# A change to a kernel

A Trainium2 kernel in raw Bass. Each change is traced through the code before it is run; then its result is given, and at the end why.

## The inputs

From the reference program:

~~~python
D_MODEL = 1024
BATCH = 1
SEQ = 512
DEPTH = 1
GRID_W = 64
CTX_LEN = 256
SSD_HEADS = 8
SSD_HEAD_DIM = 64
SSD_INNER = SSD_HEADS * SSD_HEAD_DIM
SSD_STATE = 64
SSD_GROUPS = 2
SSD_CONV = 5
SSD_XBC = SSD_INNER + 2 * SSD_GROUPS * SSD_STATE
SSD_COLS = SSD_INNER + SSD_XBC + 2 * SSD_HEADS
HG_HEADS = 4
HG_DK = 128
HG_DV = 128
HG_INNER = HG_HEADS * HG_DV
HG_COLS = 5 * HG_INNER
D_MIX = SSD_INNER + HG_INNER
IN_COLS = SSD_COLS + HG_COLS
CHUNK = 64
N_EXPERTS = 32
TOP_K = 4
D_FF = D_MODEL
SWIGLU_ALPHA = 1.702
SWIGLU_LIMIT = 7.0
MOE_BLOCK = 128
EPS = 1e-6
kernel_name = 'hybrid_ssd_hgrn2_moe_diffusion_block'
_drawn_inputs = setup_inputs
def setup_inputs(seed: int = 0) -> dict:
    key = jax.random.key(seed)
    ks = jax.random.split(key, 26)
    f32 = jnp.float32
    nrm = lambda k, shape, s: jax.random.normal(k, shape, f32) * s
    dt0 = jnp.exp(jax.random.uniform(ks[10], (DEPTH, 2, SSD_HEADS), f32, math.log(1e-3), math.log(1e-1)))
    return {
        'x': nrm(ks[0], (BATCH, SEQ, D_MODEL), 1.0),
        'c': nrm(ks[1], (BATCH, D_MODEL), 1.0),
        'ctx': nrm(ks[2], (BATCH, CTX_LEN, D_MODEL), 1.0),
        'c_ctx': nrm(ks[3], (D_MODEL,), 1.0),
        'ada_w': nrm(ks[4], (DEPTH, D_MODEL, 6 * D_MODEL), 0.5 * D_MODEL ** -0.5),
        'ada_b': nrm(ks[5], (DEPTH, 6 * D_MODEL), 0.02),
        'mix_pre_norm': 1.0 + nrm(ks[6], (DEPTH, D_MODEL), 0.02),
        'mix_post_norm': 1.0 + nrm(ks[7], (DEPTH, D_MODEL), 0.02),
        'w_in': nrm(ks[8], (DEPTH, D_MODEL, IN_COLS), D_MODEL ** -0.5),
        'w_out': nrm(ks[9], (DEPTH, D_MIX, D_MODEL), D_MIX ** -0.5),
        'ssd_conv_w': nrm(ks[11], (DEPTH, SSD_CONV, SSD_XBC), SSD_CONV ** -0.5),
        'ssd_conv_b': nrm(ks[12], (DEPTH, SSD_XBC), 0.02),
        'ssd_dt_bias': dt0 + jnp.log(-jnp.expm1(-dt0)),
        'ssd_a_log': jnp.log(jax.random.uniform(ks[13], (DEPTH, 2, SSD_HEADS), f32, 1.0, 16.0)),
        'ssd_d': 1.0 + nrm(ks[14], (DEPTH, SSD_HEADS), 0.1),
        'ssd_norm': 1.0 + nrm(ks[15], (DEPTH, SSD_INNER), 0.02),
        'hg_lb': 1.0 + nrm(ks[16], (DEPTH + 1, 2, HG_INNER), 0.1),
        'hg_norm': 1.0 + nrm(ks[17], (DEPTH, HG_INNER), 0.02),
        'ffn_pre_norm': 1.0 + nrm(ks[18], (DEPTH, D_MODEL), 0.02),
        'ffn_post_norm': 1.0 + nrm(ks[19], (DEPTH, D_MODEL), 0.02),
        'router_w': nrm(ks[20], (DEPTH, D_MODEL, N_EXPERTS), D_MODEL ** -0.5),
        'router_b': nrm(ks[21], (DEPTH, N_EXPERTS), 0.01),
        'moe_w1': nrm(ks[22], (DEPTH, N_EXPERTS, D_MODEL, 2 * D_FF), D_MODEL ** -0.5),
        'moe_b1': nrm(ks[23], (DEPTH, N_EXPERTS, 2 * D_FF), 0.02),
        'moe_w2': nrm(ks[24], (DEPTH, N_EXPERTS, D_FF, D_MODEL), D_FF ** -0.5),
        'moe_b2': nrm(ks[25], (DEPTH, N_EXPERTS, D_MODEL), 0.02),
    }
def setup_inputs(seed=0):
    import zlib
    import numpy as np
    out = dict(_drawn_inputs(seed))
    spreads = {}
    factors = {'ctx': 5.511,
     'c_ctx': 6.275,
     'mix_pre_norm': 2.938,
     'mix_post_norm': 3.113,
     'ssd_conv_b': 3.393,
     'ssd_norm': 4.904,
     'hg_lb': 8.0,
     'hg_norm': 5.884,
     'ffn_post_norm': 25.707,
     'router_b': 4.283,
     'moe_b1': 8.0,
     'moe_b2': 8.0,
     'ssd_d': 2.751}
    for name, (base, spread) in spreads.items():
        noise = np.random.default_rng([zlib.crc32(name.encode()), seed]).standard_normal(out[name].shape)
        drawn = base * np.exp(spread * noise) if base else spread * noise
        out[name] = __import__('jax').numpy.asarray(drawn.astype(out[name].dtype))
    for name, factor in factors.items():
        out[name] = (out[name] * factor).astype(out[name].dtype)
    return out
~~~

## The kernel

This version passes the check below. Parts that the changes do not touch are left out, as marked.

~~~python
from contextlib import ExitStack
import numpy as np
import concourse.bass as bass
from concourse import mybir
F32 = mybir.dt.float32
BF16 = mybir.dt.bfloat16
F16 = mybir.dt.float16
U32 = mybir.dt.uint32
ALU = mybir.AluOpType
ACT = mybir.ActivationFunctionType
AX = mybir.AxisListType.X
P = 128
D = 1024
KD = D // P
SEQ, CTX = 512, 256
GRID_W = 64
ROWS = SEQ // GRID_W
NL, NCX = SEQ // P, CTX // P
NT = NL + NCX
# ... lines 20 to 134 left out
def program(nc, x, ctx_in, cols, rows, w_ada, w_in, w_out, w_rt, w1, w2, bb, cf_in, cu_in, rc_in, out):
    with ExitStack() as es:
# ... lines 137 to 158 left out
        dts = sb("dts", [P, 5, NT, 16])
# ... lines 160 to 182 left out
        lac = at(CXR0, 2048, "p (d c n) -> p d c n", d=2, c=NCX)
        kc = at(CXR0 + 2048, 2048, "p (d c n) -> p d c n", d=2, c=NCX)
        cv = at(CXR0, 6 * CW, "p (m n) -> p m n", m=6)
        qT = at(QV0, 2048, "p (h t) -> p h t", h=HH)
        vv = at(QV0 + 2048, 3072, "p (c n) -> p c n", c=NT)
# ... lines 188 to 195 left out
        xt = at(S0, 6144, "p (b n) -> p b n", b=NT)
# ... lines 197 to 201 left out
        dtT = at(T0 + 3072, NT * P)
# ... lines 203 to 206 left out
        xs = at(S0, 3072, "p (t n) -> p t n", t=NT)
        Bt = at(S0 + 3072, 768, "p (t n) -> p t n", t=NT)
# ... lines 209 to 312 left out
        STEPS = [(0, 0), (0, 1), (1, 0), (1, 1)] + [s for t in range(NL - 1) for s in ((0, NCX + t), (1, NT - 1 - t))]
# ... lines 314 to 323 left out
        def _(sp):
# ... lines 325 to 351 left out
            for b in range(NT // 2):
# ... lines 353 to 358 left out
            sp.wait_ge(sem("x_turned"), 2 * NT)
# ... lines 360 to 464 left out
                nc.sync.dma_start(out[c * P:(c + 1) * P, :], fo[:, c]).then_inc(sem("out_done"), 16)
            sp.wait_ge(sem("out_done"), 16 * NL)
        @block.tensor
        def _(pe):
            mm = nc.tensor.matmul
            tp = nc.tensor.transpose
            def unit(u):
                name, j = u
                i = AT[group(u)]
                if i < 4:
                    pe.wait_ge(sem(f"ada_in{i}"), 16)
                else:
                    pe.wait_ge(sem(f"w_in{ROOM[group(u)]}"), 16 * ROUND[group(u)])
                if name.startswith("out"):
                    pe.wait_ge(sem("mix_read"), NL + j + 1)
                if name.startswith("out") and j:
                    pe.wait_ge(sem("x1_ready"), j)
                elif FREED[u] >= 0:
                    pe.wait_ge(sem("unit_read"), FREED[u] + 1)
                if name == "ada":
                    l = j % 4
                    b = ps[BANK[u]]
                    w = adaw[:, l] if j < 4 else Wk[ROOM[u]]
                    for k in range(2):
                        for g in range(4):
                            last = mm(b[32 * g:32 * g + 32, :], sc[:, 2 * l + k, :], w[:, k, g * 512:(g + 1) * 512],
                                      start=2 * l + k == 0, stop=2 * l + k == KD - 1)
                    last.then_inc(sem("unit_done"), 1)
                    return
                if u == ("dt", 0):
                    pe.wait_ge(sem("hn_mod"), 1)
                w, b = W[ROOM[group(u)]], ps[BANK[u]]
                if name == "dt":
                    for k in range(KD):
                        g = slice(32 * (k // 2), 32 * (k // 2) + 32)
                        mm(b[g, :], w[:, k, 240:272], hN[:, k, :], start=k % 2 == 0, stop=k % 2 == 1)
                        last = mm(ps[6][g, 0:CTX], w[:, k, 240:272], hT[:, k, 0:CTX], start=k % 2 == 0, stop=k % 2 == 1)
                    last.then_inc(sem("unit_done"), 1)
                    return
                if name == "ds":
                    pe.wait_ge(sem("unit_read"), NU["dt", 0] + 1)
                    for t in range(NT):
                        last = mm(b[:, t * 16:(t + 1) * 16], dtT[:, t * P:(t + 1) * P], quad[:, 16:32], start=True, stop=True)
                    last.then_inc(sem("unit_done"), 1)
                    return
                for k in range(KD):
                    if u == ("q", 0):
                        pe.wait_ge(sem("h_mod"), k + 1)
                    if name in ("ff", "fb", "v", "g"):
                        a = CTX + j * P if j < NL else (j - NL) * P
                        lhs = hT[:, k, a:a + P]
                        o, rhs = b, w[:, k, :]
                    elif name == "z":
                        o, lhs, rhs = b, hN[:, k, j * P:(j + 1) * P], w[:, k, :]
                    elif name == "q":
                        o, lhs, rhs = b, w[:, k, j * P:(j + 1) * P], hT[:, k, CTX:CTX + SEQ]
                    elif name in ("xl", "bl", "cl"):
                        a = dict(x=j * P, b=0, c=P)[name[0]]
                        o, lhs, rhs = b, w[:, k, a:a + P], hN[:, k, :]
                    elif name in ("xc", "bc"):
                        a = dict(x=j * P, b=0)[name[0]]
                        o, lhs, rhs = b[:, 0:CTX], w[:, k, a:a + P], hT[:, k, 0:CTX]
                    else:
                        o, lhs, rhs = b, mixT[:, k, j * P:(j + 1) * P], w[:, k, :]
                    last = mm(o, lhs, rhs, start=k == 0, stop=k == KD - 1)
                last.then_inc(sem("unit_done"), 1)
            def ada_turn():
                pe.wait_ge(sem("unit_read"), 4)
                for m in range(4):
                    last = tp(ps[3][:, m * P:(m + 1) * P], arow[:, m * P:(m + 1) * P], ident)
                last.then_inc(sem("arow_turned"), 1)
            pe.wait_ge(sem("consts_in"), 32)
            def turn_x(t):
                pe.wait_ge(sem("x_normed"), t + 1)
                for h in range(2):
                    n = 2 * t + h
                    if n >= 2:
                        pe.wait_ge(sem("h_read"), n - 1)
                    if n - 2 >= 2 * NCX:
                        pe.wait_ge(sem("hp_read"), n - 1 - 2 * NCX)
# ... lines 545 to 554 stand in the diff
                unit(u)
            lv = 0
            def sums(c):
                pe.wait_ge(sem("la_ready"), c + 1)
                if c:
                    pe.wait_ge(sem("hu_read"), HSUM[c])
                for d in range(2):
                    for h in range(HH):
                        sl = slice(h * HD, (h + 1) * HD)
                        last = mm(ps[3 + d][:, sl], la[:, d, c, sl], (le, ge)[d], start=True, stop=True)
                    last.then_inc(sem("g_done"), 1)
            sums(0)
            for c in range(NL):
                if c:
                    pe.wait_ge(sem("level_read"), 8 * c)
                for d in range(2):
                    for h in range(HH):
                        last = tp(ps[5 + d][:, h * P:(h + 1) * P], kk[:, d, c, h * HD:(h + 1) * HD], ident)
                    last.then_inc(sem("kt_done"), 1)
                pe.wait_ge(sem("kt_read"), 2 * (c + 1))
                for L in range(8):
                    pe.wait_ge(sem("level_ready"), lv + 1)
                    if lv >= 2:
                        pe.wait_ge(sem("level_read"), lv - 1)
                    for h in range(HH):
                        rhs = EE[:, lv % 2, 0, h, :] if L < 7 else qT[:, h, c * P:(c + 1) * P]
                        last = mm(ps[5 + lv % 2][:, h * P:(h + 1) * P], EE[:, lv % 2, 1, h, :], rhs, start=True, stop=True)
                    last.then_inc(sem("level_done"), 1)
                    lv += 1
                    if L == 0:
                        pe.wait_ge(sem("g_copied"), 2 * (c + 1))
                        pe.wait_ge(sem("g_read"), 2 * (c + 1))
                        for d in HDIRS[c]:
                            mm(ps[3 + d], (gt, lt)[d], la[:, d, c, :], start=True, stop=True).then_inc(sem("hd_done"), 1)
                    if (c, L) in FILL:
                        unit(FILL[c, L])
                    if L == 3:
                        pe.wait_ge(sem("unit_read"), NU["v", c] + 1)
                        pe.wait_ge(sem("hkw"), HSUM[c + 1])
                        for d in HDIRS[c]:
                            for h in range(HH):
                                sl = slice(h * HD, (h + 1) * HD)
                                last = mm(ps[3 + d][:, sl], tk[:, d, sl], vv[:, c, sl], start=True, stop=True)
                            last.then_inc(sem("hu_done"), 1)
                    if L == 5 and c + 1 < NL:
                        sums(c + 1)
                pe.wait_ge(sem("level_read"), lv)
                if c:
                    pe.wait_ge(sem("ho_read"), c)
                for h in range(HH):
                    sl = slice(h * HD, (h + 1) * HD)
                    last = mm(ps[7][:, sl], scr[:, h, :], vv[:, c, sl], start=True, stop=True)
                last.then_inc(sem("ho_done"), 1)
            pe.wait_ge(sem("la_ready"), NL + 1)
            pe.wait_ge(sem("hu_read"), HSUM[NL])
            back = list(BACK1)
            n = HSUM[NL]
            for d in range(2):
                for t in range(NCX):
                    pe.wait_ge(sem("hd_exp"), n)
                    far = 1 - t if t == d else None
                    last = mm(ps[3], (gt, lt)[d], lac[:, d, t, :], start=True, stop=far is None)
                    if far is not None:
                        last = mm(ps[3], ones, lac[:, d, far, :], start=False, stop=True)
                    last.then_inc(sem("hd_done"), 1)
                    n += 1
                    unit(back.pop(0))
                pe.wait_ge(sem("hkw"), n)
                for h in range(HH):
                    sl = slice(h * HD, (h + 1) * HD)
                    for t in range(NCX):
                        last = mm(ps[4 + d][:, sl], kc[:, d, t, sl], vv[:, NL + t, sl], start=t == 0, stop=t == NCX - 1)
                last.then_inc(sem("hctx_done"), 1)
            unit(back.pop(0))
            pe.wait_ge(sem("o_sum"), 1)
            pe.wait_ge(sem("ho_read"), NL)
            pe.wait_ge(sem("unit_read"), NU["ds", 0] + 1)
            for c in range(NL):
                if c >= 2:
                    pe.wait_ge(sem("o_sum"), c)
# ... lines 635 to 644 left out
            for d in range(2):
# ... lines 646 to 648 left out
                mm(ps[7][:, 256 + 32 * d:288 + 32 * d].rearrange("p (c n) -> p c n", n=8), (le, ge)[d], LG[:, NCX:, sl],
                   start=True, stop=True)
            mm(ps[7][:, 128:192].rearrange("p (c n) -> p c n", n=16), ones, LG[:, NCX:, :], start=True, stop=True)\
              .then_inc(sem("sdec_done"), 1)
            pe.wait_ge(sem("cv_ready"), 6)
            for t in range(NT):
                o = CX0 + t * P if t < NCX else (t - NCX) * P
# ... lines 656 to 675 left out
            pe.wait_ge(sem("xs_read"), NT)
# ... lines 677 to 699 left out
            def decays(m):
# ... lines 701 to 704 left out
                for d in range(2):
                    mm(ps[4 + d].rearrange("p (h t) -> p h t", h=HH), nidb, (gtb, ltb)[d].unsqueeze(1).to_broadcast([P, HH, P]),
                       start=True, stop=False)
                    for h in range(4):
                        a = 8 * d + 4 * g + h
                        last = mm(ps[4 + d][:, h * P:(h + 1) * P], LG[:, NCX + c, a:a + 1].to_broadcast([P, P]), (le, ge)[d],
# ... lines 711 to 715 left out
            def scores(m):
# ... lines 717 to 725 left out
                for h in range(4 * g, 4 * g + 4):
                    hs = slice(h * 64, (h + 1) * 64)
                    last = mm(ps[6][:, hs], ES[:, g, 0, h % 4, :], xs[:, NCX + c, hs], start=True, stop=True)
# ... lines 729 to 1076 left out
                pe.wait_ge(sem("act_ready"), n(4, 4))
                if more:
                    pe.wait_ge(sem("idx_ready"), n(2, 4))
                turn_act(7, 2)
                pe.wait_ge(sem("aT_ready"), n(4, 4))
                for s in range(2, 4):
                    if s % 2 == 0:
                        landed(8 + s // 2, n(32, 32))
                    down_light(s)
            for i in range(N_HEAVY):
                n = pair(i)
                do_heavy(n, SMALLS[i], i + 1 == N_HEAVY, i == 0)
                if SMALLS[i]:
                    do_small(n, rselS if SMALLS[i + 1] else rselL)
                else:
                    do_light(n)
            with pe.Fori(0, mids) as i:
                n = pair(i, N_HEAVY)
                do_mid(n)
                do_light(n)
            n = pair(mids, N_HEAVY)
            do_mid(n, False)
            do_light(n, False)
            pe.wait_ge(sem("gates_ready"), 2)
            pe.wait_ge(sem("placed_kept"), 1)
            pe.wait_ge(sem("y_ready"), n(2, 3))
            for c in range(NL):
                mm(ps[4 + c], picked[64:128, c * P:(c + 1) * P], yv[64:128, 0:512], start=True, stop=True).then_inc(sem("last_added"), 1)
                mm(ps[c], picked[0:64, c * P:(c + 1) * P], yv[0:64, 0:512], start=True, stop=False)
                pe.wait_ge(sem(f"fin_in{c}"), 16)
                for k in range(TOPK):
                    last = mm(ps[c], dg[:, c, k, :], fin[c][:, k, 0:512], start=False, stop=k == TOPK - 1)
                last.then_inc(sem("rows_summed"), 1)
        @block.scalar
        def _(act):
            A = nc.scalar.activation
            done = chained(act)
            act.wait_ge(sem("consts_in"), 32)
            act.wait_ge(sem("mod_ready"), 1)
            A(sc[:, :, 0:2], colv[:, CC["c"]].rearrange("p (k s) -> p k s", s=2), ACT.Silu).then_inc(sem("sc_ready"), 1)
            def read(u):
                name, j = u
                act.wait_ge(sem("unit_done"), NU[u] + 1)
                b = ps[BANK[u]]
                if name == "ada":
                    if j % 4 != 3:
                        if NU[u]:
                            act.wait_ge(sem("unit_read"), NU[u])
                        act.sem_inc(sem("unit_read"), 1)
                        return
                    if j > 3:
                        act.wait_ge(sem("arow_turned"), 1)
                    if j > 7:
                        act.wait_ge(sem("ada_out"), 16 * 4)
                    i = A(arow[:], b, ACT.Copy)
                elif name in ("ff", "fb"):
                    d = int(name == "fb")
                    i = A(kk[:, d, j, :] if j < NL else kc[:, d, j - NL, :], b, ACT.Sigmoid)
                elif name == "q":
                    i = A(qT[:, j, :], b, ACT.Silu)
                elif name == "v":
                    i = A(vv[:, j, :], b, ACT.Copy)
                elif name in ("xl", "bl", "cl", "xc", "bc"):
                    m = dict(x=j, b=4, c=5)[name[0]]
                    if CONVS.index(m) >= 2:
                        act.wait_ge(sem("conv_done"), CONVS.index(m) - 1)
                    else:
                        act.wait_ge(sem("raw_zeroed"), 1)
                    i = A(raw[:, m % 2, 2:2 + SEQ], b, ACT.Copy) if name[1] == "l" else \
                        A(raw[:, m % 2, 6 + SEQ:6 + SEQ + CTX], b[:, 0:CTX], ACT.Copy)
                elif name == "dt":
                    A(dtT[:, CTX:NT * P], b, ACT.Copy)
                    i = A(dtT[:, 0:CTX], ps[6][:, 0:CTX], ACT.Copy)
                elif name == "ds":
                    i = A(dts[:, 0].rearrange("p t n -> p (t n)"), b[:, 0:NT * 16], ACT.Copy)
                elif name == "g":
                    i = A(gg[:, j, :], b, ACT.Silu)
                else:
                    i = A(zz[:, j, :], b, ACT.Silu)
                i.then_inc(sem("unit_read"), 1)
# ... lines 1157 to 1162 stand in the diff
                for h in range(2):
                    n, c = 2 * t + h, t - NCX
                    act.wait_ge(sem("h_read"), n + 1)
                    to = hT[:, 4 * h:4 * h + 4, CTX:CTX + SEQ].rearrange("p k (g r) -> p k r g", r=ROWS)
                    src = ps[5 + n % 2].rearrange("p (k r g) -> p k r g", k=4, r=2)
                    for r in range(2):
# ... lines 1169 to 1180 stand in the diff
            act.wait_ge(sem("h_read"), 2 * NT)
            for k in range(KD):
                last = A(hN[:, k, :], hN[:, k, :], ACT.Identity, bias=mcol[:, k, 0:1], scale=Am[:, k, 0:1])
            last.then_inc(sem("hn_mod"), 1)
            act.wait_ge(sem("mod_ready"), 3)
            A(lbr.rearrange("p d n -> p (d n)"), lbraw[:, 0:1024], ACT.Sigmoid).then_inc(sem("sc_ready"), 1)
            for u in HEAD:
                read(u)
            def log_decay(c):
                act.wait_ge(sem("f_ready"), 2 * (c + 1))
                A(la[:, :, c, :], la[:, :, c, :], ACT.Ln).then_inc(sem("la_ready"), 1)
            def sums(c):
                if c:
                    act.wait_ge(sem("e_sub"), 7 * c)
                for d in range(2):
                    act.wait_ge(sem("g_done"), 2 * c + d + 1)
                    A(Gs[:, d].rearrange("p h t -> p (h t)"), ps[3 + d], ACT.Copy).then_inc(sem("g_copied"), 1)
            def level(c, L):
                act.wait_ge(sem("e_sub"), 7 * c + L + 1)
                e = EE[:, (8 * c + L) % 2].rearrange("p w h t -> p (w h t)")
                A(e, e, ACT.Exp).then_inc(sem("e_exp"), 1)
            log_decay(0)
            act.wait_ge(sem("bias_stored"), 48)
            sums(0)
            level(0, 0)
            for c in range(NL):
                if c:
                    act.wait_ge(sem("hu_done"), HSUM[c])
                for d in range(2):
                    A(eG[:, d].rearrange("p h t -> p (h t)"), ps[3 + d], ACT.Exp).then_inc(sem("g_read"), 1)
                for L in range(8):
                    if L + 1 < 7:
                        level(c, L + 1)
                    for f in range(7):
                        if (c, f) in FILL and FREAD[f] == L:
                            read(FILL[c, f])
                    if L == 2:
                        act.wait_ge(sem("heq"), 2 * (c + 1))
                        for d in HDIRS[c]:
                            act.wait_ge(sem("hd_done"), HSUM[c] + HDIRS[c].index(d) + 1)
                            A(tk[:, d, :], ps[3 + d], ACT.Exp).then_inc(sem("hd_exp"), 1)
                    if L == 3 and c + 1 < NL:
                        log_decay(c + 1)
                    if L == 4:
                        for d in HDIRS[c]:
                            act.wait_ge(sem("hu_done"), HSUM[c] + HDIRS[c].index(d) + 1)
                            A(kk[:, d, c, :], ps[3 + d], ACT.Copy).then_inc(sem("hu_read"), 1)
                if c + 1 < NL:
                    sums(c + 1)
                    level(c + 1, 0)
                act.wait_ge(sem("ho_done"), c + 1)
                A(vv[:, c, :], ps[7], ACT.Copy).then_inc(sem("ho_read"), 1)
            act.wait_ge(sem("f_ready"), 2 * NT)
            A(lac, lac, ACT.Ln).then_inc(sem("la_ready"), 1)
            back = list(BACK1)
            n = HSUM[NL]
            for m in range(2 * NCX):
                if m >= 2:
                    act.wait_ge(sem("hkw"), n - 1)
                act.wait_ge(sem("hd_done"), n + 1)
                A(tk[:, n % 2, :], ps[3], ACT.Exp).then_inc(sem("hd_exp"), 1)
                n += 1
                read(back.pop(0))
            t3 = dts[:, 3]
            act.wait_ge(sem("dt_ready"), 1)
            done(A(t3, t3, ACT.Exp, scale=-1.0), "dt_log")
            done(A(t3, t3, ACT.Ln, bias=1.0), "dt_log")
            A(eal[:], row["alog"], ACT.Exp).then_inc(sem("dt_log"), 1)
            def smooth(j):
                act.wait_ge(sem("conv_done"), j + 1)
                A(cv[:, CONVS[j]], cv[:, CONVS[j]], ACT.Silu).then_inc(sem("cv_ready"), 1)
            for m in range(4):
                while back[0] != ("xl", m):
                    read(back.pop(0))
                read(back.pop(0))
                read(back.pop(0))
                smooth(m)
            read(back.pop(0))
            smooth(4)
            smooth(5)
# ... lines 1261 to 1295 left out
            def square_rows(c):
# ... lines 1297 to 1301 left out
                act.wait_ge(sem("r_ms"), NT + 2 * c + 1)
# ... lines 1303 to 1305 left out
                act.wait_ge(sem("r_ms"), NT + 2 * c + 2)
# ... lines 1307 to 1383 left out
                gate_light(n(4, 3))
                keep_light(0, n(4, 3))
                if more:
                    act.wait_ge(sem("xg_turned"), n(3, 4))
                    spread_heavy(0)
                gate_light(n(4, 4))
                if not more:
                    A(ss[:, 2, 7:8], ones[:, 0:1], ACT.Sqrt)
                keep_light(1, n(4, 4))
                if more:
                    act.wait_ge(sem("xg_turned"), n(3, 5))
                    spread_heavy(1)
                act.wait_ge(sem("down"), n(8, 8))
                act.wait_ge(sem("heavy_moved"), n(1, 2))
                A(yv[:, 0:512], ps[4], ACT.Copy).then_inc(sem("y_ready"), 1)
            def do_small(n):
                gate_light(n(4, 4), 2)
                act.wait_ge(sem("act_turned"), n(4, 5))
                A(aTL[:, :, 0:SMALL].rearrange("p (g j) t -> p g j t", g=4),
                  ps[6][:, 0:256].rearrange("p (j g t) -> p g j t", j=2, g=4), ACT.Copy).then_inc(sem("aT_ready"), 2)
                for h in range(2):
                    act.wait_ge(sem("xg_turned"), n(3, 4 + h))
                    spread_heavy(h)
                act.wait_ge(sem("down"), n(8, 8))
                act.wait_ge(sem("heavy_moved"), n(1, 2))
                A(yv[:, 0:256], ps[4][:, 0:256], ACT.Copy).then_inc(sem("y_ready"), 1)
            for i in range(N_HEAVY):
                n = pair(i)
                for hf in range(2):
                    gate_heavy(n(4, hf + 1))
                    keep_heavy(hf, n(4, hf + 1))
                see_light(n)
                keep_y(n)
                if SMALLS[i]:
                    do_small(n)
                else:
                    do_light(n)
            with act.Fori(0, mids) as i:
                n = pair(i, N_HEAVY)
                gate_light(n(4, 1))
                see_light(n)
                keep_mid(n(4, 1))
                gate_heavy(n(4, 2))
                keep_rest(n(4, 2))
                keep_y(n, 768)
                do_light(n)
            n = pair(mids, N_HEAVY)
            gate_light(n(4, 1))
            see_light(n)
            keep_mid(n(4, 1))
            gate_heavy(n(4, 2))
            keep_rest(n(4, 2))
            act.wait_ge(sem("placed_turned"), 1)
            A(picked, ps[3], ACT.Copy).then_inc(sem("placed_kept"), 1)
            keep_y(n, 768)
            do_light(n, False)
            for c in range(NL):
                act.wait_ge(sem("f_sum"), c + 1)
                A(junk3[:, 512:D], fo[:, c, 512:D], ACT.Square, accum_out=ss[:, 0, 4 + c:5 + c])
                act.wait_ge(sem("rows_summed"), NL + c + 2)
                done(A(junk3[:, 0:512], ps[c], ACT.Square, accum_out=ss[:, 0, c:c + 1]), "r_sq")
                act.wait_ge(sem("r_ms"), NT + 2 * NL + c + 1)
                A(ss[:, 2, c:c + 1], ss[:, 1, c:c + 1], ACT.Sqrt, scale=1.0 / D).then_inc(sem("r_rt"), 1)
        @block.vector
        def _(v):
            tt, ts, stt, cp = nc.vector.tensor_tensor, nc.vector.tensor_scalar, nc.vector.scalar_tensor_tensor, nc.vector.tensor_copy
            done = chained(v)
            def mean(s, col, width, count):
                v.wait_ge(sem(f"{s}_sq"), count)
                done(ts(ss[:, 1, col], ss[:, 0, col], 1.0 / width, EPS, ALU.mult, ALU.add), f"{s}_ms")
                v.wait_ge(sem(f"{s}_rt"), count)
                done(nc.vector.reciprocal(ss[:, 1, col], ss[:, 2, col]), "v_chain")
            done(v.memset(sc[:], 0.0), "mod_ready")
            v.memset(ones3[:], 1.0)
            def norm_x(t):
                mean("r", slice(t, t + 1), D, t + 1)
                done(ts(xt[:, t, :], xt[:, t, :], ss[:, 1, t:t + 1], None, ALU.mult), "x_normed")
            def store_x(t):
                for h in range(2):
                    v.wait_ge(sem("x_turned"), 2 * t + h + 1)
# ... lines 1464 to 1474 stand in the diff
                    colv[:, CC["adb"]][:, 0:16].rearrange("p (g m) -> p g m", g=4).unsqueeze(3).to_broadcast([P, 4, 4, 2]), ALU.add), "v_chain")
            v.wait_ge(sem("consts_in"), 32)
            done(stt(Am[:], mcol[:, 8:16, :], 1.0, heads(colv[:, CC["mpre"]], 2), ALU.add, ALU.mult), "mod_ready")
            v.wait_ge(sem("hp_read"), 2 * NL)
            for k in range(KD):
                for s, o in ((1, hT[:, k, 0:CTX]), (0, hT[:, k, CTX:CTX + SEQ])):
                    last = ts(o, o, Am[:, k, s:s + 1], mcol[:, k, s:s + 1], ALU.mult, ALU.add)
                last.then_inc(sem("h_mod"), 1)
            v.wait_ge(sem("rows_in"), 16)
            done(tt(lbraw[:, 0:1024], lbraw[:, 0:1024], lbraw[:, 1024:2048], ALU.subtract), "mod_ready")
            v.wait_ge(sem("sc_ready"), 2)
            done(ts(oml, lbr, -1.0, 1.0, ALU.mult, ALU.add), "v_chain")
            def split_bias(n):
                b, r = bsrc[0:NE, :], n // 2
                if n == 0:
                    v.wait_ge(sem("bias_src"), 16)
                if n % 2 == 0:
                    done(cp(bparts[0:NE, r, :], b), "bias_split")
                else:
                    done(tt(b, b, bparts[0:NE, r, :], ALU.subtract), "bias_split")
            for n in range(5):
                split_bias(n)
            def forget(u):
                d, j = int(u[0] == "fb"), u[1]
                v.wait_ge(sem("unit_read"), NU[u] + 1)
                kd, ld = (kk[:, d, j], la[:, d, j]) if j < NL else (kc[:, d, j - NL], lac[:, d, j - NL])
                done(tt(ld, kd, oml[:, d], ALU.mult), "v_chain")
                done(tt(ld, ld, lbr[:, d], ALU.add), "v_chain")
                done(ts(kd, ld, -1.0, 1.0, ALU.mult, ALU.add), "f_ready")
            for u in HEAD:
                if u[0] == "q":
                    v.wait_ge(sem("unit_read"), NU[u] + 1)
                    done(ts(qT[:, u[1]], qT[:, u[1]], HD ** -0.5, None, ALU.mult), "v_chain")
                else:
                    forget(u)
            v.wait_ge(sem("post_in"), 32)
            done(nc.vector.tensor_reduce(quad[:], ident.rearrange("p (g j) -> p j g", g=4), AX, ALU.add), "v_chain")
            lv = 0
            def conv(m):
                cw, cb = colv[:, CC["cw"]], colv[:, CC["cb"]]
                r = raw[:, m % 2]
                done(ts(cv[:, m, :], r[:, 0:CW], cw[:, 5 * m:5 * m + 1], cb[:, m:m + 1], ALU.mult, ALU.add), "v_chain")
                for k in range(1, TAPS):
                    done(stt(cv[:, m, :], r[:, k:k + CW], cw[:, 5 * m + k:5 * m + k + 1], cv[:, m, :], ALU.mult, ALU.add),
                         "conv_done" if k == TAPS - 1 else "v_chain")
            for c in range(NL):
                cs = slice(c * P, (c + 1) * P)
                def halves(t, s):
                    w = t.rearrange("p h (b w s) -> p (h b) w s", w=2, s=s)
                    return w[:, :, 0, :], w[:, :, 1, :]
                def subtract(L, lv):
                    s = LEVELS[L]
                    if lv >= 2:
                        v.wait_ge(sem("level_done"), lv - 1)
                    gfl, gfr = halves(Gs[:, 0], s)
                    gbl, gbr = halves(Gs[:, 1], s)
                    ql, qr = halves(EE[:, lv % 2, 0], s)
                    kl, kr = halves(EE[:, lv % 2, 1], s)
                    sh = list(gfl.shape)
                    mf, mb = gfl[:, :, s - 1:s].to_broadcast(sh), gbr[:, :, 0:1].to_broadcast(sh)
                    tt(qr, gfr, mf, ALU.subtract)
                    tt(ql, gbl, mb, ALU.subtract)
                    tt(kl, mf, gfl, ALU.subtract)
                    tt(kr, mb, gbr, ALU.subtract).then_inc(sem("e_sub"), 1)
                def multiply(L, lv):
                    s = LEVELS[L]
                    v.wait_ge(sem("e_exp"), 7 * c + L + 1)
                    kl, kr = halves(EE[:, lv % 2, 1], s)
                    fl, _ = halves(kT[:, 0], s)
                    _, br = halves(kT[:, 1], s)
                    tt(EE[:, lv % 2, 0], EE[:, lv % 2, 0], qT[:, :, cs], ALU.mult)
                    tt(kl, kl, fl, ALU.mult)
                    tt(kr, kr, br, ALU.mult).then_inc(sem("level_ready"), 1)
                def keep(L, lv):
                    v.wait_ge(sem("level_done"), lv + 1)
                    src = ps[5 + lv % 2].rearrange("p (h t) -> p h t", h=HH)
                    if L == 0:
                        ins = cp(scr, src)
                    else:
                        ins = nc.vector.copy_predicated(scr, cu[:, L - 1, :].unsqueeze(1).to_broadcast([P, HH, P]), src)
# ... lines 1555 to 1595 left out
            for d in range(2):
                for t in range(NCX):
# ... lines 1598 to 1602 left out
            done(tt(r0, r0, row["dtb"].unsqueeze(1).to_broadcast([P, NT, 16]), ALU.add), "v_chain")
# ... lines 1604 to 1619 left out
            for j, m in enumerate(CONVS):
                v.wait_ge(sem("unit_read"), NU[{4: ("bc", 0), 5: ("cl", 0)}.get(m, ("xc", m))] + 1)
                conv(m)
                if j == 1:
                    v.wait_ge(sem("dt_log"), 3)
                    done(tt(dt_, dt_, t3, ALU.add), "dt_ready")
                    done(stt(lg_, dt_, -1.0, eal[:].unsqueeze(1).to_broadcast([P, NT, 16]), ALU.mult, ALU.mult), "dt_ready")
                    done(ts(r0, dt_, 1e-37, None, ALU.max), "dt_ready")
            for t in range(NT):
# ... lines 1629 to 1634 left out
            done(tt(tot[:, 1], r0[:, NCX:], tot[:, 1], ALU.subtract), "dt_ready")
# ... lines 1636 to 1667 left out
            for n, (d, t) in enumerate(STEPS):
# ... lines 1669 to 1675 left out
                else:
                    c = t - NCX
# ... lines 1678 to 1711 left out
            def finish_y(c):
                y = ys[:, c % 2]
                done(tt(split(yt), split(xs[:, NCX + c]), heads(row["dsk"]), ALU.mult), "v_chain")
# ... lines 1715 to 1731 left out
            def add_rows(c):
                n = NT + 2 * c + 1
# ... lines 1734 to 1965 left out
            for c in range(NL + 1):
# ... lines 1967 to 1973 left out
                if c:
                    n, o = NT + 2 * NL + c, fo[:, c - 1]
# ... lines 1976 to 2086 left out
~~~

## The check

Each version is built for the chip and then run in the instruction-level simulator with its race detector on. The run must end, and the outputs must be finite and agree with the reference within bounds. A version can fail by a data race, a semaphore race, a deadlock, NaN or inf, wrong values, a read of memory that it has not written, or a refusal by the build. The simulator fills memory that was never written with NaN and refuses most reads of bytes that still belong to an earlier tile.

## Change 1, to the kernel above

~~~diff
--- before.py
+++ after.py
@@ -545,10 +545,11 @@
                     for m in range(4):
                         last = tp(ps[5 + n % 2][:, m * P:(m + 1) * P], xt[:, t, (4 * h + m) * P:(4 * h + m + 1) * P], ident)
                     last.then_inc(sem("x_turned"), 1)
-            for t in range(NT):
+            for t in range(NCX):
                 turn_x(t)
             pe.wait_ge(sem("sc_ready"), 1)
             for l in range(4):
+                turn_x(NCX + l)
                 unit(("ada", l))
             ada_turn()
             for u in HEAD:
@@ -1157,6 +1158,7 @@
             def square_x(t):
                 act.wait_ge(sem(f"x_in{t // 2}"), 16)
                 done(A(junk, xt[:, t, :], ACT.Square, accum_out=ss[:, 0, t:t + 1]), "r_sq")
+            def root_x(t):
                 act.wait_ge(sem("r_ms"), t + 1)
                 A(ss[:, 2, t:t + 1], ss[:, 1, t:t + 1], ACT.Sqrt).then_inc(sem("r_rt"), 1)
             def order_x(t):
@@ -1169,12 +1171,12 @@
                         last = A(to[:, :, 2 * c + r, :], src[:, :, r, :], ACT.Copy)
                     last.then_inc(sem("hp_read"), 1)
             square_x(0)
-            square_x(1)
+            for t in range(1, NT):
+                square_x(t)
+                root_x(t - 1)
+            root_x(NT - 1)
             for t in range(NCX, NT):
-                square_x(t)
-                if t > NCX:
-                    order_x(t - 1)
-            order_x(NT - 1)
+                order_x(t)
             for l in range(4):
                 read(("ada", l))
             act.wait_ge(sem("mod_ready"), 2)
@@ -1464,11 +1466,12 @@
                     ks = slice(4 * h, 4 * h + 4)
                     to = hT[:, ks, t * P:(t + 1) * P] if t < NCX else hN[:, ks, (t - NCX) * P:(t - NCX + 1) * P]
                     done(cp(to, ps[5 + (2 * t + h) % 2].rearrange("p (k t) -> p k t", k=4)), "h_read")
-            for t in range(NT + 1):
-                if t < NT:
-                    norm_x(t)
-                if t:
+            for t in range(NT):
+                norm_x(t)
+                if 1 <= t < NT - 1:
                     store_x(t - 1)
+            for t in range(NT - 2, NT + 1):
+                store_x(t - 1)
             v.wait_ge(sem("arow_turned"), 1)
             done(tt(mcol[:].rearrange("p (g m) s -> p g m s", g=4),
                     ps[3].rearrange("p (m g z) -> p g m z", m=4, g=4)[:, :, :, 0:2],
~~~

### Trace

**Step 1, the diff by hunk.**
- Hunk 1 (tensor queue): `turn_x` for t = 0, 1 stays ahead of `sc_ready`. `turn_x(2..5)` is interleaved with `unit(("ada", 0..3))`. It touches ps[5], ps[6] and the ada banks, and `x_normed`, `h_read`, `hp_read`, `x_turned`.
- Hunk 2 (scalar queue): `square_x` is split. The Sqrt becomes `root_x`, with its wait on `r_ms` and its increment of `r_rt`.
- Hunk 3 (scalar queue): the six squares run with roots one behind, then `root_x(NT - 1)`, and all of `order_x(2..5)` comes after them.
- Hunk 4 (vector queue): the `norm_x`/`store_x` loop is re-cut. It touches `r_ms`, `x_normed`, `h_read`, `x_turned`, and writes to hT and hN.

**Step 2, constants.** SEQ = 512 and CTX = 256, so NL = 4, NCX = 2, NT = 6. There are 12 transposed halves, n = 0..11, and half n uses bank 5 + n % 2.

**Step 3, hunk 1: `sc_ready`.** Does moving four turns behind `pe.wait_ge(sem("sc_ready"), 1)` close a loop? The increment comes from the Silu at the head of the scalar queue. That Silu waits only for `consts_in` and `mod_ready` 1, and `mod_ready` is raised by the vector memset of `sc` before any `norm_x`. Nothing in the x path precedes it, so this wait is harmless.

**Step 4, hunk 1: the waits inside `turn_x`.** For n >= 2 the queue waits `h_read >= n - 1`. For n - 2 >= 2 * NCX, that is n >= 6, it also waits `hp_read >= n - 1 - 2 * NCX`.
- t = 0: n = 0, 1 have no read-back wait.
- t = 2: n = 4 wants `h_read` 3, n = 5 wants 4, and neither has an `hp_read` wait.
- t = 3: n = 6 wants `h_read` 5 and `hp_read` 1; n = 7 wants 6 and 2.
- t = 5: n = 11 wants `h_read` 10 and `hp_read` 6.

So the first half of `turn_x(3)` cannot issue until the scalar engine has ordered half 4.

**Step 5, hunk 2: split of the square.** The Square still raises `r_sq` and the Sqrt still raises `r_rt`, each once per t. `mean` on the vector queue waits `r_sq` t + 1, raises `r_ms`, waits `r_rt` t + 1, then takes the reciprocal. With `square_x(t)` ahead of `root_x(t - 1)`, vector needs only the square of t - 1 to raise `r_ms` t, and that square is already issued. The columns of `ss` are distinct per t. The shared `junk` output is written by consecutive squares on one engine, each passed to `done`, which likely waits for it; the body of `chained` is left out. The split alone blocks nothing.

**Step 6, hunk 3: where `order_x` stands now.** The scalar order is square 0; square 1, root 0; square 2, root 1; square 3, root 2; square 4, root 3; square 5, root 4; root 5; then order 2, 3, 4, 5. Before the change, `order_x(2)` came after `square_x(3)`, whose Sqrt needed only `r_ms` 4. Now the first `hp_read` increment stands behind `root_x(5)`, which executes `act.wait_ge(sem("r_ms"), t + 1)` with t = 5, so `r_ms` 6. Another source of `hp_read` would loosen this. The vector queue later waits `hp_read` for 2 * NL = 8, exactly the eight halves of `order_x(2..5)`, and no other printed line increments it.

**Step 7, hunk 4: vector order by hand.** The first loop stores when `1 <= t < NT - 1`, i.e. t = 1, 2, 3, 4.
- t = 0: norm 0.
- t = 1: norm 1, store 0.
- t = 2: norm 2, store 1.
- t = 3: norm 3, store 2.
- t = 4: norm 4, store 3.
- t = 5: norm 5.

The second loop runs t = 4, 5, 6 and stores 3, 4, 5. Store 3 therefore appears twice, and its first copy stands before norm 5.

**Step 8, is the first `store_x(3)` able to complete?** It executes `v.wait_ge(sem("x_turned"), 2 * t + h + 1)`, which for t = 3, h = 0 is 7. At that point vector has raised `r_ms` to 5, `x_normed` to 5 and `h_read` to 6 (stores 0, 1, 2).
- Tensor: turns 0, 1, 2 give `x_turned` 6. `turn_x(3)`, n = 6, has `x_normed` 4 and `h_read` 5 satisfied, but needs `hp_read` 1.
- Scalar: root 4 passes on `r_ms` 5; root 5 waits for `r_ms` 6. `hp_read` is 0.
- Vector: waits `x_turned` 7, and only afterwards issues norm 5, the source of `r_ms` 6.

The cycle is `x_turned` 7 → `hp_read` 1 → `r_ms` 6 → first `store_x(3)` → `x_turned` 7.

**Step 9, could some other increment break it?** The later waits on `r_ms` start at NT + 2c + 1, so six increments belong to this phase, one per `norm_x`. `x_turned` is incremented in `turn_x` only, and sync's wait for 2 * NT = 12 agrees with twelve halves. All three queues run their own stream in order, and the Trainium skill's overview says separate engines synchronize only through semaphores, so none can skip its blocked wait. No timing changes the cycle.

**Step 10, the rest of hunk 4.** Were the queue to advance, the second `store_x(3)` would read ps[5] with only `x_turned` >= 7. `turn_x(4)`, n = 8, could already be writing bank 5, since its `h_read` 7 and `hp_read` 3 do not depend on that second read. `h_read` would also total 14 instead of 12, so waits of halves 8 to 11 would pass early. Those faults lie behind the hang and are never reached.

**Step 11, ada units between turns.** `unit(("ada", 0))` precedes `turn_x(3)`. Its bank values are left out and it raises only `unit_done`. It supplies neither `hp_read` nor `r_ms`, so it does not help.

**Step 12, weighing.** The three-engine cycle in steps 6 to 8 is met first and holds on every schedule. The duplicated store and its bank 5 race come later in program order and stay unreached. The forecast is a deadlock with vector at `x_turned` 7, tensor at `hp_read` 1 and scalar at `r_ms` 6.

Verdict before the run: it deadlocks (chance of passing: 2 in 100).

### Result

The version deadlocked.

~~~text
DeadlockException: Deadlock detected!
simulate(): machine quiescent with 26 timeline(s) still parked — deadlock:
  core 0 I-3784: parked on SemWait { wait: SyncWait { sync_type: semaphore, id: 222, ant_name: Some("r_ms"), wait_mode: sem_ge_imm, wait_value: Some(6), wait_reg: None }, receive_overhead_ns: 8 }
  core 0 I-452: parked on SemWait { wait: SyncWait { sync_type: semaphore, id: 158, ant_name: Some("hp_read"), wait_mode: sem_ge_imm, wait_value: Some(1), wait_reg: None }, receive_overhead_ns: 29 }
[cut]
~~~

## Trying a fix

Step 8 found it: I-3784 is the scalar queue's `root_x(5)` on `r_ms` 6, I-452 is `turn_x(3)` on `hp_read` 1. The cut part likely holds vector's `x_turned` 7. The repair must leave one `store_x(3)`, after norm 5, so the bound `NT - 1` is at fault.

~~~diff
--- before.py
+++ after.py
@@ -1469,5 +1469,5 @@
             for t in range(NT):
                 norm_x(t)
-                if 1 <= t < NT - 1:
+                if 1 <= t < NT - 2:
                     store_x(t - 1)
             for t in range(NT - 2, NT + 1):
~~~

The first loop now stores 0, 1, 2, which need `x_turned` 6 at most and no `hp_read`. Norm 5 then raises `r_ms` to 6, `root_x(5)` passes, and `order_x(2)` frees `turn_x(3)`. Stores 3, 4, 5 follow once each, so `h_read` totals 12 and the early bank 5 release is gone. The remaining risk is left out: a `FREED` value or bank of the ada units that clashes with the interleaved turns. It seems small. Chance of passing: 86 in 100.

The patched version passed the check.

The run confirms that the deadlock is gone and the outputs agree; the patched version was not run on a chip. The patch cures the fault and gives up store 3 ahead of norm 5. "must leave one `store_x(3)`, after norm 5" is too strong: one copy could stay there if scalar ran `order_x(2)` before `root_x(5)`. No hunk was tested alone.

## Why change 1 failed

The deciding rule comes from the code: each queue issues its waits in order, so a wait must not stand ahead of the only step that can lead to its release. A chip would hang too, because the Trainium skill's overview says that engines synchronize only through semaphores.

In the kernel before the change, `order_x(2)` followed `square_x(3)`, whose Sqrt needed only `r_ms` 4, which norm 3 raises, so store 3 could stand before norm 5.

The trace in hindsight. The verdict was right. Step 8 decided it, on the vector order of step 7 and the scalar order of step 6. The result confirms the tensor and scalar waits, and the patched version's pass bears out the vector one.

Step 10's waits that pass early are, for halves 8 to 11, those of `order_x` (`h_read` 9 to 12); in `turn_x` only halves 10 and 11 are affected.

The second fault, store 3 run twice with its bank 5 race, was never reached. The patched version does not have it. Steps 5 and 11 note left-out lines (`chained`, the ada banks); the verdict does not rest on them.

To carry over. When a step that releases other engines is moved behind a later wait on its own engine, check that whatever that wait needs is issued, on its own queue, ahead of any wait that depends on the moved step. For a loop that is cut in two, list the indices of both halves to find any run twice or too early.
